# A change to a kernel

A Trainium2 kernel in raw Bass. Each change is traced through the code before it is run; then its result is given, and at the end why.

## The inputs

From the reference program:

~~~python
D_MODEL = 1024
BATCH = 1
SEQ = 512
DEPTH = 2
CHUNK = 64
Q_BLOCK = 128
HEAD_DIM = 64
ROPE_THETA = 10000.0
NORM_EPS = 1e-6
SB_HEADS = 8
SB_WIDTH = SB_HEADS * HEAD_DIM
SW_HEADS = 8
SW_KV_HEADS = 2
SW_WINDOW = 128
SW_WINDOW_CHUNKS = SW_WINDOW // CHUNK
SW_WIDTH = SW_HEADS * HEAD_DIM
SW_KV_WIDTH = SW_KV_HEADS * HEAD_DIM
DF_HEADS = 4
DF_WIDTH = DF_HEADS * 2 * HEAD_DIM
N_BRANCH = 3
IN_SPLIT_WIDTHS = (SB_WIDTH, SB_WIDTH, SB_WIDTH, SB_WIDTH,
                   SW_WIDTH, SW_KV_WIDTH, SW_KV_WIDTH, SW_WIDTH,
                   DF_WIDTH, DF_WIDTH, DF_WIDTH, DF_WIDTH,
                   N_BRANCH * D_MODEL)
IN_WIDTH = sum(IN_SPLIT_WIDTHS)
kernel_name = "hybrid_stickbreak_swa_sink_diffattn_adaln"
_drawn_inputs = setup_inputs
def setup_inputs(seed: int = 0) -> dict:
    key = jax.random.key(seed)
    ks = jax.random.split(key, 20)
    def nrm(k, shape, std):
        return jax.random.normal(k, shape, jnp.float32) * std
    return {
        "x": nrm(ks[0], (BATCH, SEQ, D_MODEL), 1.0),
        "c": nrm(ks[1], (BATCH, D_MODEL), 1.0),
        "norm_gain": 1.0 + nrm(ks[2], (DEPTH, D_MODEL), 0.01),
        "w_ada": nrm(ks[3], (DEPTH, D_MODEL, 3 * D_MODEL), 0.5 * D_MODEL ** -0.5),
        "b_ada": nrm(ks[4], (DEPTH, 3 * D_MODEL), 0.02),
        "w_in": nrm(ks[5], (DEPTH, D_MODEL, IN_WIDTH), D_MODEL ** -0.5),
        "sinks": nrm(ks[6], (DEPTH, SW_HEADS), 0.5),
        "lambda_q1": nrm(ks[7], (DEPTH, HEAD_DIM), 0.1),
        "lambda_k1": nrm(ks[8], (DEPTH, HEAD_DIM), 0.1),
        "lambda_q2": nrm(ks[9], (DEPTH, HEAD_DIM), 0.1),
        "lambda_k2": nrm(ks[10], (DEPTH, HEAD_DIM), 0.1),
        "df_subln_gain": 1.0 + nrm(ks[11], (DEPTH, 2 * HEAD_DIM), 0.01),
        "w_sb_out": nrm(ks[12], (DEPTH, SB_WIDTH, D_MODEL), SB_WIDTH ** -0.5),
        "w_sw_out": nrm(ks[13], (DEPTH, SW_WIDTH, D_MODEL), SW_WIDTH ** -0.5),
        "w_df_out": nrm(ks[14], (DEPTH, DF_WIDTH, D_MODEL), DF_WIDTH ** -0.5),
        "w_out": nrm(ks[15], (DEPTH, D_MODEL, D_MODEL), D_MODEL ** -0.5),
        "final_gain": 1.0 + nrm(ks[16], (D_MODEL,), 0.01),
    }
def setup_inputs(seed=0):
    import zlib
    import numpy as np
    out = dict(_drawn_inputs(seed))
    spreads = {}
    factors = {'norm_gain': 8.0,
     'b_ada': 3.63,
     'sinks': 8.0,
     'lambda_q1': 8.0,
     'lambda_k1': 8.0,
     'lambda_q2': 8.0,
     'lambda_k2': 8.0,
     'df_subln_gain': 8.0,
     'final_gain': 5.725}
    for name, (base, spread) in spreads.items():
        noise = np.random.default_rng([zlib.crc32(name.encode()), seed]).standard_normal(out[name].shape)
        drawn = base * np.exp(spread * noise) if base else spread * noise
        out[name] = __import__('jax').numpy.asarray(drawn.astype(out[name].dtype))
    for name, factor in factors.items():
        out[name] = (out[name] * factor).astype(out[name].dtype)
    return out
~~~

## The kernel

This version passes the check below. Parts that the changes do not touch are left out, as marked.

~~~python
import math
from contextlib import ExitStack
import numpy as np
import concourse.bass as bass
from concourse import mybir
F32 = mybir.dt.float32
F32R = mybir.dt.float32r
ALU = mybir.AluOpType
ACT = mybir.ActivationFunctionType
AX = mybir.AxisListType
P = 128
D = 1024
S = 512
DEPTH = 2
HD = 64
EPS = 1e-6
KT = D // P
QB = S // P
BW = 512
BKT = BW // P
CW = 256
SCALE = HD ** -0.5
CLIP = 30.0
# ... lines 24 to 28 left out
SB, DF, SW = 0, 1, 2
# ... lines 30 to 47 left out
    for br in range(3):
        columns(("z", br), Z_COL[br], 2)
        tiles[-4:] = [("z", 4 * br + i) + t[2:] for i, t in enumerate(tiles[-4:])]
        for half in range(2):
# ... lines 52 to 59 left out
CHUNKS, TILES = plan_chunks_and_tiles()
# ... lines 61 to 71 left out
BATCHES = ([(SB, j, i) for j in range(4) for i in range(QB)] + [(DF, j, i) for j in range(4) for i in range(QB)]
           + [(SW, g, i) for g in range(2) for i in range(QB)])
NB = len(BATCHES)
SCORE_SLOTS = (list(range(10, 26)) + list(range(26, 38)) + list(range(42, 46)) + [50, 51, 53, 54, 56, 57, 62, 64])
SCORES_AT = {s: b for b, s in enumerate(SCORE_SLOTS)}
MIX_AT = {s + 3: b for b, s in enumerate(SCORE_SLOTS)}
# ... lines 78 to 80 left out
FILLS_OF = {SB: 2, DF: 1, SW: 2}
# ... lines 82 to 104 left out
TURN, PIECE = plan_turns()
NTURN, NPIECE = len(TURN), len(PIECE)
TURNS_BEFORE = 2
ROPES = [t for t, x in enumerate(TILES) if x[0] in ("swq", "swk", "dfq", "dfk")]
COPIES = [t for t, x in enumerate(TILES) if x[0] in ("swq", "swk", "swv", "dfq", "dfk")]
SIGMOIDS = [t for t, x in enumerate(TILES) if x[0] in ("z", "g")]
TMP_USE = {t: u for u, t in enumerate(COPIES + SIGMOIDS)}
# ... lines 112 to 117 left out
SIG_NO = {t: n for n, t in enumerate(SIGMOIDS)}
def program(nc, x, c, norm_gain, w_ada, b_ada, w_in, sinks, lambda_q1, lambda_k1, lambda_q2, lambda_k2,
# ... lines 120 to 124 left out
    with ctx:
# ... lines 126 to 134 left out
        def sem(name):
            return ctx.enter_context(nc.semaphore(name))
# ... lines 137 to 141 left out
        xm = sb("xm", [P, KT, S])
        off_sbq = place[0]
        sbq = sb("sbq", [P, 4, S])
# ... lines 145 to 147 left out
        sbv = sb("sbv", [P, QB, BW])
        off_swq = place[0]
        swq = sb("swq", [P, 4, S])
        swk = sb("swk", [P, 2, S])
        swv = sb("swv", [P, QB, P])
        dfq = sb("dfq", [P, 4, S])
        dfk = sb("dfk", [P, 4, S])
        dfv = sb("dfv", [P, QB, BW])
        tmp = sb("tmp", [P, 2, S])
        off_swapped = place[0]
        swapped = sb("swapped", [P, 2, S])
# ... lines 159 to 164 left out
        rstd = sb("rstd", [P, S])
# ... lines 166 to 168 left out
        cols = sb("cols", [P, 88])
# ... lines 170 to 172 left out
        lam_in = sb("lam_in", [P, DEPTH, 4, HD], at=off_swapped)
        lam_w = sb("lam_w", [P, DEPTH, 2, HD])
        lam_s = sb("lam_s", [P, DEPTH, 2, 2])
# ... lines 176 to 187 left out
        out_rows = sb("out_rows", [P, QB, D], at=off_sbk)
# ... lines 189 to 194 left out
        c_row, ng_row, ba_row, sg_row, fg_row = 0, 8, 8 + 8 * DEPTH, 8 + 32 * DEPTH, 8 + 33 * DEPTH
        n_rows = fg_row + 8
        proj = [pb(f"proj{i}", [P, S]) for i in range(2)]
        score = [pb(f"score{i}", [P, 2, S]) for i in range(2)]
        turned = pb("turned", [P, S])
        mixed = pb("mixed", [P, S])
        raw_in = [sem(f"raw_in{i}") for i in range(2)]
        w_hi_done, w_lo_done = sem("w_hi_done"), sem("w_lo_done")
        table_in, x_in, rows_in, small_in = sem("table_in"), sem("x_in"), sem("rows_in"), sem("small_in")
        ones_set, x_turned = sem("ones_set"), sem("x_turned")
        c_exp, c_step, lam_step, lam_exp = sem("c_exp"), sem("c_step"), sem("lam_step"), sem("lam_exp")
# ... lines 206 to 210 left out
        mod_done, gate_done, gs_done, lc_done = sem("mod_done"), sem("gate_done"), sem("gs_done"), sem("lc_done")
        a_scaled, a_full, a_hi_done, a_lo_done = sem("a_scaled"), sem("a_full"), sem("a_hi_done"), sem("a_lo_done")
        m_hi_done, m_lo_done = sem("m_hi_done"), sem("m_lo_done")
        proj_done, tmp_in = sem("proj_done"), sem("tmp_in")
        swap_in = [sem(f"swap_in{i}") for i in range(2)]
        rope_cos, rope_sin, rope_done, k_twice = sem("rope_cos"), sem("rope_sin"), sem("rope_done"), sem("k_twice")
        sbq_done, sbk_done, v_done = sem("sbq_done"), sem("sbk_done"), sem("v_done")
        scores_done = sem("scores_done")
        sb_weights, df_weights, sw_weights = sem("sb_weights"), sem("df_weights"), sem("sw_weights")
        turn_done, turn_free, piece_used = sem("turn_done"), sem("turn_free"), sem("piece_used")
        mix_done, mix_kept = sem("mix_done"), sem("mix_kept")
        sb_clip, sb_exp, sb_log, sb_soft, sb_cut = (sem("sb_clip"), sem("sb_exp"), sem("sb_log"), sem("sb_soft"),
                                                    sem("sb_cut"))
        sb_scan, sb_arg, sb_cap = sem("sb_scan"), sem("sb_arg"), sem("sb_cap")
        df_mask, df_max, df_neg, df_exp = sem("df_mask"), sem("df_max"), sem("df_neg"), sem("df_exp")
        df_rec, df_lam, df_part = sem("df_rec"), sem("df_lam"), sem("df_part")
        sw_mask, sw_max, sw_neg, sw_gap = sem("sw_mask"), sem("sw_max"), sem("sw_neg"), sem("sw_gap")
# ... lines 228 to 241 stand in the diff
            kind, i, _, _ = TILES[t]
            return {
                "sbq": lambda: (sbq_done, L * 4 + i + 1),
                "sbk": lambda: (sbk_done, L * 4 + i + 1),
                "sbv": lambda: (v_done, L * 8 + i + 1),
                "dfv": lambda: (v_done, L * 8 + 4 + i + 1),
# ... lines 248 to 254 stand in the diff
            kind, i, _, _ = TILES[t]
            if kind == "swv":
                return turn_done, turn_no(L, "swv") + 1
            if kind == "z":
                return y_lo_done, L * 12 + i + 1
            if kind == "g":
                return g_done, L * 24 + i + 1
            return rope_done, L * len(ROPES) + ROPE_NO[t] + 1
        def scores_read(L, b):
            if BATCHES[b][0] == SB:
                return sb_arg, L * 16 + b + 1
            if BATCHES[b][0] == DF:
# ... lines 267 to 276 left out
        def _(sp):
# ... lines 278 to 286 left out
            def load_chunk(L, ch):
                what, at, width = CHUNKS[ch]
# ... lines 289 to 323 left out
            with sp.Fori(0, DEPTH) as L:
# ... lines 325 to 327 left out
                for n in range(KT):
                    sp.wait_ge(x_new, (L + 1) * KT)
                    sp.dma_start(x_kept[n], xm[:, n, :]).then_inc(x_out, 16)
                for ch in range(2, NC + 1):
                    if ch == NC - 2:
                        for n in range(KT):
                            sp.wait_ge(x_out, (L + 1) * 16 * KT)
                            sp.wait_ge(m_lo_done, L * KT + n + 1)
                            sp.dma_start(xm[:, n, :], x_kept[n]).then_inc(x_back[n], 16)
                    sp.wait_ge(w_lo_done, L * NC + ch - 1)
                    if ch < NC:
                        load_chunk(L, ch)
                    else:
                        load_chunk((L + 1) % DEPTH, 0)
                    for t in range(FIRST_TILE[ch - 2], LAST_TILE[ch - 2] + 1):
                        around_tile(L, t)
# ... lines 344 to 353 stand in the diff
                for i, v in enumerate((lambda_q1, lambda_k1, lambda_q2, lambda_k2)):
                    pool.dma_start(lam_in[:, l, i, :], v[l].partition_broadcast(P)).then_inc(small_in, 16)
                pool.dma_start(sink_in[:, l, :], sinks[l].partition_broadcast(P)).then_inc(small_in, 16)
                pool.dma_start(li_in[:, l, :], layer_table[l].partition_broadcast(P)).then_inc(small_in, 16)
            def add_squares(Lp):
                for n in range(1, KT - 1):
# ... lines 360 to 362 left out
                    nc.gpsimd.tensor_tensor(wts[:, 0, 1, :], wts[:, 0, 0, :] if n == 1 else wts[:, 0, 1, :],
                                            wts[:, n % 2, 0, :], ALU.add).then_inc(sq_sum, 1)
            def rope(L, t):
# ... lines 366 to 368 left out
                nc.gpsimd.tensor_tensor(tmp[:, s, :], tmp[:, s, :], cos, ALU.mult).then_inc(rope_cos, 1)
                nc.gpsimd.tensor_tensor(swapped[:, s, :], swapped[:, s, :], sin, ALU.mult).then_inc(rope_sin, 1)
# ... lines 371 to 380 left out
            def ada_piece(L, e):
# ... lines 382 to 387 left out
                nc.gpsimd.tensor_tensor(v[:, 0:4], v[:, 0:4], v[:, 4:8], ALU.add).then_inc(ada_part, 1)
                pool.wait_ge(ada_part, 2 * m - 1)
                nc.gpsimd.tensor_tensor(v[:, 0:2], v[:, 0:2], v[:, 2:4], ALU.add).then_inc(ada_part, 1)
# ... lines 391 to 393 left out
                nc.gpsimd.tensor_tensor(ada_acc[:], v[:, 0, :], v[:, 1, :], ALU.add).then_inc(ada_sum, 1)
            pool.wait_ge(c_step, 3)
            add_squares(0)
            with pool.Fori(0, DEPTH) as L:
                for k in range(KT):
                    pool.wait_ge(a_hi_done, L * KT + k + 1)
# ... lines 400 to 410 stand in the diff
                        nc.gpsimd.tensor_tensor(y_lo[:, z % 4, :], tmp[:, s, :], y_hi[:, z % 4, :].bitcast(F32),
                                                ALU.subtract).then_inc(y_lo_done, 1)
                    if t + 2 in ADA_AT:
# ... lines 414 to 416 left out
                    for n in M_SPLITS.get(t - 1, ()):
                        pool.wait_ge(m_hi_done, L * KT + n + 1)
                        nc.gpsimd.tensor_tensor(a_lo[:, n, :], xm[:, n, :], a_hi[:, n, :].bitcast(F32),
                                                ALU.subtract).then_inc(m_lo_done, 1)
                add_squares(L + 1)
        @block.tensor
        def _(pe):
            def sum_squares(Lp, first=False):
                pe.wait_ge(sq_sum, Lp * 6 + 6)
                if not first:
                    pe.wait_ge(mix_kept, Lp * NB)
# ... lines 428 to 437 left out
            for k in range(KT):
                if k >= 2:
                    pe.wait_ge(x_new, k - 1)
                for m in range(QB):
                    last = nc.tensor.transpose(proj[k % 2][:, m * P:(m + 1) * P], x_rows[:, m, k * P:(k + 1) * P],
# ... lines 443 to 445 left out
            for k in range(KT):
                pe.wait_ge(ada_first_in[k % 4], 16 * (k // 4 + 1))
                for n in range(4):
                    last = nc.tensor.matmul(score[n // 2][0:1, n % 2, :], ccol[:, 2, k:k + 1],
# ... lines 450 to 455 left out
            for n in range(16):
                if n % 8 == 0:
                    pe.wait_ge(ada_row_kept[n // 8], 1)
                last = nc.tensor.matmul(turned[:, n:n + 1], ada_row[0:1, n * P:(n + 1) * P], ones[0:1, 0:1],
                                        start=True, stop=True)
            last.then_inc(turn_done, 1)
            def first_tiles(L):
                pe.wait_ge(w_lo_done, L * NC + 1)
                pe.wait_ge(x_new, (L + 1) * KT)
                W = [w[:, 0].rearrange("p (k n) -> p k n", k=KT) for w in (w_hi, w_lo)]
                for k in range(KT):
                    pe.wait_ge(a_lo_done, L * KT + k + 1)
                    for t in range(2):
                        for term in range(3):
                            last = nc.tensor.matmul(proj[t][:], W[(0, 0, 1)[term]][:, k, t * P:(t + 1) * P],
# ... lines 471 to 474 left out
            def tile_quarter(L, t, quarter):
# ... lines 476 to 480 left out
                if kind in ("sbv", "dfv"):
                    W = [w[:, ch % 2].rearrange("p (k n) -> p k n", k=KT) for w in (w_hi, w_lo)]
                    for n in range(12 * quarter, 12 * quarter + 12):
# ... lines 484 to 486 left out
                        last = nc.tensor.matmul(bank[:, m * CW:(m + 1) * CW], act[:, k, tok:tok + P],
                                                W[(0, 1, 0)[term]][:, k, :], start=(n % 24 == 0), stop=(n % 24 == 23))
                else:
                    kts = BKT if kind == "o" else KT
                    width = CHUNKS[ch][2] if kind != "o" else 512
                    W = [w[:, ch % 2, 0:kts * width].rearrange("p (k n) -> p k n", k=kts) for w in (w_hi, w_lo)]
                    R = (y_hi, y_lo) if kind == "o" else (a_hi, a_lo)
                    per = 3 * kts // 4
                    for n in range(per * quarter, per * quarter + per):
# ... lines 496 to 500 left out
                        last = nc.tensor.matmul(bank[:], W[(0, 0, 1)[term]][:, k, part * P:(part + 1) * P],
# ... lines 502 to 505 left out
            def scores(L, b):
# ... lines 507 to 519 left out
                for half in range(2):
                    h = slice(HD * half, HD * half + HD)
                    if br == SW:
                        lo = P if i == 0 else HD
                        for pair in range(2):
                            last = nc.tensor.matmul(out_[:, half, 256 * pair + lo:256 * pair + 256],
                                                    swq[h, 2 * j + pair, q0:q0 + P],
                                                    swk[h, j, q0 - P + lo:q0 + P], start=True, stop=True)
                    else:
                        q, k = (sbq, sbk) if br == SB else (dfq, dfk)
                        last = nc.tensor.matmul(out_[:, half, 0:n], q[h, j, q0:q0 + P], k[h, j, 0:n],
                                                start=True, stop=True)
                last.then_inc(scores_done, 1)
            def turn_weights(L, b, f):
                br, j, i = BATCHES[b]
                W = wts[:, b % 2]
# ... lines 536 to 538 left out
                if br == SW:
                    blocks = [W[:, half, 256 * f + P * kk:256 * f + P * kk + P]
                              for half in range(2) for kk in range(2) if i or kk]
                else:
                    blocks = [W[:, f, P * m:P * m + P] for m in range(i + 1)]
                for n, blk in enumerate(blocks):
                    last = nc.tensor.transpose(turned[:, n * P:(n + 1) * P], blk, ident)
                last.then_inc(turn_done, 1)
            def mix(L, b, f):
                br, j, i = BATCHES[b]
                g = PIECE[(b, f)]
                W = wT[:, g % 2]
                pe.wait_ge(turn_free, turn_no(L, ("mix", b, f)) + 1)
                if f == 0:
                    if b:
                        pe.wait_ge(mix_kept, L * NB + b)
                    if br == SB and j == 0 and i == 0:
                        pe.wait_ge(v_done, L * 8 + 4)
                    if br == DF and i == 0:
                        pe.wait_ge(v_done, L * 8 + 4 + 2 * (j // 2) + 2)
                if br == SW:
                    kks = (0, 1) if i else (1,)
                    for half in range(2):
                        for x_, kk in enumerate(kks):
                            blk = half * len(kks) + x_
                            last = nc.tensor.matmul(mixed[HD * half:HD * half + HD, f * P:(f + 1) * P],
                                                    swv[:, i - 1 + kk, HD * j:HD * j + HD],
                                                    W[:, blk * P:(blk + 1) * P],
                                                    start=(x_ == 0), stop=(x_ == len(kks) - 1))
                else:
                    for m in range(i + 1):
                        if br == SB:
                            o_, v = mixed[HD * f:HD * f + HD, 0:P], sbv[:, m, P * j + HD * f:P * j + HD * f + HD]
                        else:
                            o_, v = mixed[:, 0:P], dfv[:, m, P * j:P * j + P]
                        last = nc.tensor.matmul(o_, v, W[:, m * P:(m + 1) * P], start=(m == 0), stop=(m == i))
                last.then_inc(piece_used, 1)
            with pe.Fori(0, DEPTH) as L:
                first_tiles(L)
                for t in range(2, NT):
                    b = MIX_AT.get(t)
                    fills = FILLS_OF[BATCHES[b][0]] if b is not None else 0
# ... lines 581 to 593 left out
                    if t == SWV_AT:
# ... lines 595 to 597 left out
                        for m in range(QB):
                            last = nc.tensor.transpose(turned[:, m * P:(m + 1) * P],
# ... lines 600 to 615 left out
            for n in range(KT):
# ... lines 617 to 619 left out
                for m in range(QB):
                    last = nc.tensor.transpose(proj[n % 2][:, m * P:(m + 1) * P], tmp[:, n % 2, m * P:(m + 1) * P],
                                               ident)
                last.then_inc(f_turned, 1)
        @block.scalar
        def _(act):
            def square(Lp, n):
                act.wait_ge(x_new, Lp * KT + n + 1)
                if n >= 2:
                    act.wait_ge(sq_sum, Lp * 6 + max(n - 2, 1))
                nc.scalar.activation(wts[:, n % 2, 0, :], xm[:, n, :], ACT.Square).then_inc(sq_done, 1)
            def rms(Lp):
                act.wait_ge(sq_total, Lp + 1)
                nc.scalar.activation(rstd[:], mixed[:], ACT.Ln, bias=eps, scale=1.0 / D).then_inc(ms_log, 1)
                act.wait_ge(ms_log, Lp + 1)
                nc.scalar.activation(rstd[:], rstd[:], ACT.Exp, scale=-0.5).then_inc(rstd_done, 1)
            eps = EPS
# ... lines 637 to 646 stand in the diff
                if ch >= 2:
                    act.wait_ge(proj_done, L * NT + LAST_TILE[ch - 2] + 1)
                w = KT * P if ch % NC >= NC - 2 else KT * CW
                nc.scalar.copy(w_hi[:, ch % 2, 0:w], w_raw[:, ch % 2, 0:w]).then_inc(w_hi_done, 1)
            act.wait_ge(raw_in[0], 16)
            nc.scalar.copy(w_hi[:, 0], w_raw[:, 0]).then_inc(w_hi_done, 1)
            act.wait_ge(ada_used, KT)
            nc.scalar.copy(ada_row[0:1, 0:D].rearrange("p (a n) -> p a n", a=2), score[0][0:1]
                           ).then_inc(ada_row_kept[0], 1)
            def weights_out(L, b):
                n, W = (BATCHES[b][2] + 1) * P, wts[:, b % 2]
                act.wait_ge(sb_cap, L * 16 + b + 1)
                nc.scalar.activation(W[:, :, 0:n], W[:, :, 0:n], ACT.Exp).then_inc(sb_weights, 1)
            def sigmoid(L, t):
# ... lines 661 to 675 stand in the diff
                if br == SB:
                    act.wait_ge(sb_clip, L * 16 + b + 1)
                    nc.scalar.activation(wk1[:, :, 0:n], wk1[:, :, 0:n], ACT.Exp).then_inc(sb_exp, 1)
                else:
                    act.wait_ge(df_neg, L * 16 + b - 16 + 1)
                    act.wait_ge(*weights_ready(L, b - 1))
                    for half in range(2):
                        last = nc.scalar.activation(wk1[:, half, 0:n], score[b % 2][:, half, 0:n], ACT.Exp,
                                                    bias=stat[:, b % 2, 1, half:half + 1],
                                                    accum_out=stat[:, b % 2, 2, half:half + 1])
                        last.then_inc(df_exp, 1)
# ... lines 687 to 690 left out
            def sw_exponentials(L, b):
                br, j, q = BATCHES[b]
                e, W, lo = b - 32, wts[:, b % 2], HD if q else P
                act.wait_ge(sw_neg, L * 8 + e + 1)
                act.wait_ge(turn_done, turn_no(L, ("mix", b - 2, FILLS_OF[BATCHES[b - 2][0]] - 1)) + 1)
                for hh in range(4):
                    half, pair = hh % 2, hh // 2
                    last = nc.scalar.activation(W[:, half, 256 * pair + lo:256 * pair + 256],
                                                score[b % 2][:, half, 256 * pair + lo:256 * pair + 256],
                                                ACT.Exp, bias=stat[:, b % 2, 1, hh:hh + 1],
                                                accum_out=stat[:, b % 2, 2, hh:hh + 1])
# ... lines 702 to 707 stand in the diff
                n = (4 if q else 2) * P if br == SW else (q + 1) * P
                if g >= 2:
                    act.wait_ge(piece_used, L * NPIECE + g - 1)
                act.wait_ge(turn_done, turn_no(L, ("mix", b, f)) + 1)
                nc.scalar.copy(wT[:, g % 2, 0:n], turned[:, 0:n]).then_inc(turn_free, 1)
            with act.Fori(0, DEPTH) as L:
                for k in range(KT):
                    act.wait_ge(a_full, L * KT + k + 1)
                    nc.scalar.copy(a_hi[:, k, :], wts[:, k % 2, 1, :]).then_inc(a_hi_done, 1)
                for t, (kind, i, ch, part) in enumerate(TILES):
# ... lines 718 to 723 stand in the diff
                        exponentials(L, b)
                    if fills:
                        piece(L, mb, 0)
                    if t - 1 in SIG_NO:
                        sigmoid(L, t - 1)
                    if br == SB:
                        logarithms(L, b)
                    if fills == 2:
                        piece(L, mb, 1)
                    if br == SW:
# ... lines 734 to 736 left out
                    if t + 1 in NORM_AT:
                        j = NORM_AT[t + 1]
                        act.wait_ge(mix_kept, L * NB + 32)
# ... lines 740 to 757 left out
                    if t in COPY_NO:
# ... lines 759 to 762 left out
                        nc.scalar.mul(tmp[:, u % 2, :], bank[:], SCALE if kind in ("swq", "dfq") else 1.0
                                      ).then_inc(tmp_in, 1)
                    elif kind == "sbq":
                        act.wait_ge(proj_done, L * NT + t + 1)
                        nc.scalar.mul(sbq[:, i, :], bank[:], SCALE).then_inc(sbq_done, 1)
                    elif kind == "w" and i:
                        square(L + 1, i - 1)
                    for n in M_SPLITS.get(t, ()):
                        act.wait_ge(proj_done, L * NT + slot_of("g", 23) + 1)
                        act.wait_ge(merged, L * 16 + 8 + n + 1)
# ... lines 773 to 788 stand in the diff
            nc.vector.reciprocal(ccol[:, 0, :], ccol[:, 1, :]).then_inc(c_step, 1)
            dve.wait_ge(c_step, 2)
# ... lines 791 to 796 stand in the diff
            dve.wait_ge(lam_step, 3)
            nc.vector.tensor_tensor(layer_cols[:, :, 0:1], lam_s[:, :, 0, 0:1], li_in[:, :, 0:1], ALU.subtract
                                    ).then_inc(lam_step, 1)
# ... lines 800 to 809 stand in the diff
            dve.wait_ge(ada_used, KT)
            nc.vector.tensor_copy(ada_row[0:1, D:2 * D].rearrange("p (a n) -> p a n", a=2), score[1][0:1]
                                  ).then_inc(ada_row_kept[1], 1)
            dve.wait_ge(turn_done, 2)
            nc.vector.tensor_copy(mod_next[:, 0:16], turned[:, 0:16]).then_inc(turn_free, 1)
            def split_lo(L, ch):
                dve.wait_ge(w_hi_done, L * NC + ch + 1)
                w = KT * P if ch % NC >= NC - 2 else KT * CW
                nc.vector.tensor_tensor(w_lo[:, ch % 2, 0:w], w_raw[:, ch % 2, 0:w], w_hi[:, ch % 2, 0:w].bitcast(F32),
                                        ALU.subtract).then_inc(w_lo_done, 1)
            def soften(L, b):
                br, j, q = BATCHES[b]
# ... lines 822 to 862 left out
            def softmax_with_sink(L, b):
# ... lines 864 to 869 left out
                nc.vector.tensor_tensor(st[:, 5, :], st[:, 2, :], st[:, 4, :], ALU.add).then_inc(sw_sum, 1)
# ... lines 871 to 873 left out
                nc.vector.tensor_tensor(four(W, lo), four(W, lo),
                                        by_head(st[:, 0, :]).unsqueeze(3).broadcast_to([P, 2, 2, 256 - lo]), ALU.mult
                                        ).then_inc(sw_weights, 1)
            def clip(L, t):
# ... lines 878 to 888 stand in the diff
                e = tmp[:, s, :]
                dve.wait_ge(z_sig, m)
                nc.vector.tensor_tensor(e, proj[t % 2][:], e, ALU.mult).then_inc(z_silu, 1)
                dve.wait_ge(z_silu, m)
                dve.wait_ge(mix_kept, L * NB + (16, 32, NB)[br])
                if br == DF:
                    dve.wait_ge(norm_rstd, L * 4 + j + 1)
                    nc.vector.tensor_tensor(e, e, wk2[:, j % 2, :], ALU.mult).then_inc(norm_used, 1)
                    dve.wait_ge(norm_used, L * 4 + j + 1)
                    nc.vector.scalar_tensor_tensor(out=e, in0=dfq[:, j, :], scalar=df_gain, in1=e, op0=ALU.mult,
                                                   op1=ALU.mult).then_inc(z_full, 1)
                else:
                    nc.vector.tensor_tensor(e, e, (sbq if br == SB else swq)[:, j, :], ALU.mult).then_inc(z_full, 1)
# ... lines 902 to 913 left out
            with dve.Fori(0, DEPTH) as L:
# ... lines 915 to 934 left out
                for t, (kind, i, ch, part) in enumerate(TILES):
                    b = SCORES_AT.get(t - 1)
                    if b is not None:
# ... lines 938 to 951 left out
                        else:
# ... lines 953 to 955 left out
                            nc.vector.memset(v[0:HD, :, :, 192:256], NEG).then_inc(sw_mask, 1)
                            dve.wait_ge(turn_done, turn_no(L, ("mix", b - 2, FILLS_OF[BATCHES[b - 2][0]] - 1)) + 1)
                            if q:
                                nc.vector.memset(v[HD:P, :, :, 64:128], NEG)
                            nc.vector.memset(wts[:, b % 2].rearrange("p a (b n) -> p a b n", b=2)[:, :, :, 0:HD], 0.0
                                             ).then_inc(sw_mask, 1)
                            dve.wait_ge(sw_mask, 2 * m)
                            nc.vector.tensor_reduce(by_head(st[:, 0, :]), four(sc[:], lo), AX.X, ALU.max
                                                    ).then_inc(sw_max, 1)
                            dve.wait_ge(sw_max, m)
                            nc.vector.scalar_tensor_tensor(out=st[:, 1, :], in0=st[:, 0, :], scalar=-1.0,
                                                           in1=neg_sink[:, 4 * j:4 * j + 4], op0=ALU.mult,
                                                           op1=ALU.min).then_inc(sw_neg, 1)
# ... lines 969 to 976 stand in the diff
                        gate_branch(L, t - 1)
                    if b is not None:
                        if br == SB:
                            soften(L, b)
                        elif br == DF:
# ... lines 982 to 998 stand in the diff
                                              ).then_inc(turn_free, 1)
                    if t in ADA_AT:
                        e = ADA_AT[t]
# ... lines 1002 to 1004 left out
                    if t == GATE_AT:
                        dve.wait_ge(turn_free, turn_no(L, ("ada", 7)) + 1)
                        nc.vector.tensor_tensor(mod[:, 16:24], mod_next[:, 16:24],
                                                cols[:, bass.ds(ba_row + 24 * L + 16, 8)], ALU.add
                                                ).then_inc(gate_done, 1)
                    bank = proj[t % 2]
                    if kind in ("sbk", "sbv", "dfv"):
# ... lines 1012 to 1014 left out
                        else:
                            v, cc = (sbv if kind == "sbv" else dfv), i // 2 * CW
                            nc.vector.tensor_copy(v[:, 2 * part:2 * part + 2, cc:cc + CW],
# ... lines 1018 to 1022 left out
                    elif kind == "w":
                        dve.wait_ge(gate_done, L + 1)
                        dve.wait_ge(x_back[i], (L + 1) * 16)
                        dve.wait_ge(proj_done, L * NT + t + 1)
# ... lines 1027 to 1045 stand in the diff
    inv = np.float32(1.0) / (np.float32(10000.0) ** (np.arange(0, HD, 2, dtype=np.float32) / np.float32(HD)))
    ang = inv[:, None] * np.arange(S, dtype=np.float32)[None, :]
    cos, sin = np.cos(ang), np.sin(ang)
    tables = np.concatenate([np.eye(P), below, np.where(below, 0.0, NEG), np.tile(cos, (4, 1)),
                             np.concatenate([-sin, sin, -sin, sin])], axis=1).astype(np.float32)
    first = [0.8 - 0.6 * math.exp(-0.3 * i) for i in range(DEPTH)]
# ... lines 1052 to 1068 left out
~~~

## The check

Each version is built for the chip and then run in the instruction-level simulator with its race detector on. The run must end, and the outputs must be finite and agree with the reference within bounds. A version can fail by a data race, a semaphore race, a deadlock, NaN or inf, wrong values, a read of memory that it has not written, or a refusal by the build. The simulator fills memory that was never written with NaN and refuses most reads of bytes that still belong to an earlier tile.

## Change 1, to the kernel above

~~~diff
--- before.py
+++ after.py
@@ -228,14 +228,12 @@
         sw_exp, sw_sink, sw_sum, sw_rec = sem("sw_exp"), sem("sw_sink"), sem("sw_sum"), sem("sw_rec")
         norm_sq, norm_rstd, norm_used = sem("norm_sq"), sem("norm_rstd"), sem("norm_used")
         z_silu, z_full = sem("z_silu"), sem("z_full")
-        u_in, u_exp, u_log, zu_arg, gu_arg, z_sig = (sem("u_in"), sem("u_exp"), sem("u_log"), sem("zu_arg"),
-                                                     sem("gu_arg"), sem("z_sig"))
+        u_in, u_exp, u_log, u_arg, z_sig = sem("u_in"), sem("u_exp"), sem("u_log"), sem("u_arg"), sem("z_sig")
         y_hi_done, y_lo_done = sem("y_hi_done"), sem("y_lo_done")
         g_done, o_mul, merged = sem("g_done"), sem("o_mul"), sem("merged")
         x_back = [sem(f"x_back{i}") for i in range(KT)]
         x_new, x_out = sem("x_new"), sem("x_out")
-        f_scaled, f_full, f_turned, f_kept, out_done = (sem("f_scaled"), sem("f_full"), sem("f_turned"),
-                                                        sem("f_kept"), sem("out_done"))
+        f_full, f_turned, f_kept, out_done = sem("f_full"), sem("f_turned"), sem("f_kept"), sem("out_done")
         def turn_no(L, key):
             return TURNS_BEFORE + L * NTURN + TURN[key]
         def tile_read(L, t):
@@ -248,7 +246,7 @@
                 "z": lambda: (z_silu, L * 12 + i + 1),
                 "o": lambda: (o_mul, L * 24 + i + 1),
                 "w": lambda: (x_new, (L + 1) * KT + i + 1),
-                "g": lambda: (u_in, L * 36 + SIG_NO[t] + 1),
+                "g": lambda: (u_arg, L * 36 + SIG_NO[t] + 1),
             }.get(kind, lambda: (tmp_in, L * len(COPIES) + COPY_NO[t] + 1))()
         def tmp_used(L, u):
             t = next(t for t in TMP_USE if TMP_USE[t] == u)
@@ -344,10 +342,12 @@
                     for t in range(FIRST_TILE[ch], LAST_TILE[ch] + 1) if ch < NC else ():
                         if t in ADA_AT and ADA_AT[t]:
                             load_ada(L, ADA_AT[t])
-            for m in range(QB):
-                sp.wait_ge(f_kept, KT)
-                sp.dma_start(out[0, m * P:(m + 1) * P, :], out_rows[:, m, :]).then_inc(out_done, 16)
-            sp.wait_ge(out_done, 16 * QB)
+            for half in range(2):
+                cc = slice(half * BW, (half + 1) * BW)
+                sp.wait_ge(f_kept, 4 * half + 4)
+                sp.dma_start(out[0].rearrange("(m p) d -> p m d", p=P)[:, :, cc], out_rows[:, :, cc]
+                             ).then_inc(out_done, 16)
+            sp.wait_ge(out_done, 32)
         @block.gpsimd
         def _(pool):
             for l in range(DEPTH):
@@ -400,11 +400,6 @@
                     nc.gpsimd.tensor_tensor(a_lo[:, k, :], wts[:, k % 2, 1, :], a_hi[:, k, :].bitcast(F32),
                                             ALU.subtract).then_inc(a_lo_done, 1)
                 for t, (kind, i, ch, part) in enumerate(TILES):
-                    if t - 1 in SIG_NO and TILES[t - 1][0] == "g":
-                        s, g = TMP_USE[t - 1] % 2, TILES[t - 1][1]
-                        pool.wait_ge(u_log, L * 36 + SIG_NO[t - 1] + 1)
-                        nc.gpsimd.tensor_tensor(tmp[:, s, :], tmp[:, s, :], swapped[:, s, :], ALU.subtract
-                                                ).then_inc(gu_arg, 1)
                     if t - 1 in SIG_NO and TILES[t - 1][0] == "z":
                         s, z = TMP_USE[t - 1] % 2, TILES[t - 1][1]
                         pool.wait_ge(y_hi_done, L * 12 + z + 1)
@@ -637,10 +632,10 @@
             nc.scalar.preload_act_table_set("natural_log_exp_and_others")
             act.wait_ge(turn_free, 1)
             nc.scalar.activation(ccol[:, 0, :], cols[:, c_row:c_row + 8], ACT.Exp, scale=-1.0).then_inc(c_exp, 1)
+            for n in range(KT):
+                square(0, n)
             act.wait_ge(lam_step, 2)
             nc.scalar.activation(lam_s[:, :, 1, :], lam_s[:, :, 0, :], ACT.Exp).then_inc(lam_exp, 1)
-            for n in range(KT):
-                square(0, n)
             rms(0)
             def split_hi(L, ch):
                 act.wait_ge(raw_in[ch % 2], (L * NRAW + (ch + 1) // 2 + (1 - ch % 2)) * 16)
@@ -661,15 +656,14 @@
                 kind, i, _, _ = TILES[t]
                 s, m = TMP_USE[t] % 2, L * 36 + SIG_NO[t] + 1
                 act.wait_ge(u_in, m)
-                nc.scalar.activation(swapped[:, s, :], tmp[:, s, :], ACT.Exp).then_inc(u_exp, 1)
+                nc.scalar.activation(swapped[:, s, :], tmp[:, s, :], ACT.Exp, scale=-1.0).then_inc(u_exp, 1)
                 act.wait_ge(u_exp, m)
                 nc.scalar.activation(swapped[:, s, :], swapped[:, s, :], ACT.Ln, bias=1.0).then_inc(u_log, 1)
+                act.wait_ge(u_arg, m)
                 if kind == "z":
-                    act.wait_ge(zu_arg, L * 12 + i + 1)
-                    nc.scalar.activation(tmp[:, s, :], tmp[:, s, :], ACT.Exp).then_inc(z_sig, 1)
+                    nc.scalar.activation(tmp[:, s, :], tmp[:, s, :], ACT.Exp, scale=-1.0).then_inc(z_sig, 1)
                 else:
-                    act.wait_ge(gu_arg, L * 24 + i + 1)
-                    nc.scalar.activation(sbq[:, i % 4, :], tmp[:, s, :], ACT.Exp).then_inc(g_done, 1)
+                    nc.scalar.activation(sbq[:, i % 4, :], tmp[:, s, :], ACT.Exp, scale=-1.0).then_inc(g_done, 1)
             def exponentials(L, b):
                 br, j, q = BATCHES[b]
                 n = (q + 1) * P
@@ -702,6 +696,15 @@
                     last.then_inc(sw_exp, 1)
                 act.wait_ge(sw_gap, L * 8 + e + 1)
                 nc.scalar.activation(stat[:, b % 2, 4, :], stat[:, b % 2, 3, :], ACT.Exp).then_inc(sw_sink, 1)
+            def keep_mixed(L, b):
+                br, j, q = BATCHES[b]
+                act.wait_ge(piece_used, L * NPIECE + PIECE[(b, FILLS_OF[br] - 1)] + 1)
+                if br == SW:
+                    nc.scalar.copy(swq[:, 2 * j:2 * j + 2, q * P:(q + 1) * P],
+                                   mixed[:, 0:2 * P].rearrange("p (a n) -> p a n", a=2)).then_inc(mix_kept, 1)
+                else:
+                    nc.scalar.copy((sbq if br == SB else dfq)[:, j, q * P:(q + 1) * P], mixed[:, 0:P]
+                                   ).then_inc(mix_kept, 1)
             def piece(L, b, f):
                 br, j, q = BATCHES[b]
                 g = PIECE[(b, f)]
@@ -718,6 +721,8 @@
                     b, mb = SCORES_AT.get(t - 1), MIX_AT.get(t)
                     br = BATCHES[b][0] if b is not None else None
                     fills = FILLS_OF[BATCHES[mb][0]] if mb is not None else 0
+                    if t - 1 in MIX_AT:
+                        keep_mixed(L, MIX_AT[t - 1])
                     if t - 2 in SCORES_AT and BATCHES[SCORES_AT[t - 2]][0] == SB:
                         weights_out(L, SCORES_AT[t - 2])
                     if br in (SB, DF):
@@ -773,16 +778,15 @@
                         nc.scalar.copy(a_hi[:, n, :], xm[:, n, :]).then_inc(m_hi_done, 1)
                 square(L + 1, KT - 1)
                 rms(L + 1)
+            for n in range(KT):
+                act.wait_ge(f_turned, n + 1)
+                nc.scalar.copy(out_rows[:, :, n * P:(n + 1) * P],
+                               proj[n % 2][:].rearrange("p (m n) -> p m n", m=QB)).then_inc(f_kept, 1)
         @block.vector
         def _(dve):
             nc.vector.memset(ones[:], 1.0).then_inc(ones_set, 1)
             dve.wait_ge(turn_done, 1)
             nc.vector.tensor_copy(cols[:, 0:n_rows], turned[:, 0:n_rows]).then_inc(turn_free, 1)
-            dve.wait_ge(small_in, DEPTH * 6 * 16)
-            nc.vector.tensor_tensor(lam_w[:], lam_in[:, :, 0::2, :], lam_in[:, :, 1::2, :], ALU.mult
-                                    ).then_inc(lam_step, 1)
-            dve.wait_ge(lam_step, 1)
-            nc.vector.tensor_reduce(lam_s[:, :, 0, :], lam_w[:], AX.X, ALU.add).then_inc(lam_step, 1)
             dve.wait_ge(c_exp, 1)
             nc.vector.tensor_scalar(ccol[:, 1, :], ccol[:, 0, :], 1.0, None, ALU.add).then_inc(c_step, 1)
             dve.wait_ge(c_step, 1)
@@ -791,6 +795,14 @@
             dve.wait_ge(turn_free, 1)
             nc.vector.tensor_tensor(ccol[:, 2, :], ccol[:, 0, :], cols[:, c_row:c_row + 8], ALU.mult
                                     ).then_inc(c_step, 1)
+            for k in range(KT):
+                dve.wait_ge(x_turned, k + 1)
+                nc.vector.tensor_copy(xm[:, k, :], proj[k % 2][:]).then_inc(x_new, 1)
+            dve.wait_ge(small_in, DEPTH * 6 * 16)
+            nc.vector.tensor_tensor(lam_w[:], lam_in[:, :, 0::2, :], lam_in[:, :, 1::2, :], ALU.mult
+                                    ).then_inc(lam_step, 1)
+            dve.wait_ge(lam_step, 1)
+            nc.vector.tensor_reduce(lam_s[:, :, 0, :], lam_w[:], AX.X, ALU.add).then_inc(lam_step, 1)
             dve.wait_ge(lam_exp, 1)
             nc.vector.tensor_tensor(lam_s[:, :, 0, 0:1], lam_s[:, :, 1, 1:2], lam_s[:, :, 1, 0:1], ALU.subtract
                                     ).then_inc(lam_step, 1)
@@ -800,10 +812,6 @@
             nc.vector.tensor_tensor(layer_cols[:, :, 1:2], cols[:, sg_row:fg_row].unsqueeze(2), li_in[:, :, 1:2],
                                     ALU.mult).then_inc(lam_step, 1)
             nc.vector.tensor_scalar(layer_cols[:, :, 2:10], sink_in[:], -1.0, None, ALU.mult).then_inc(lam_step, 1)
-            dve.wait_ge(c_step, 3)
-            for k in range(KT):
-                dve.wait_ge(x_turned, k + 1)
-                nc.vector.tensor_copy(xm[:, k, :], proj[k % 2][:]).then_inc(x_new, 1)
             dve.wait_ge(w_hi_done, 1)
             nc.vector.tensor_tensor(w_lo[:, 0], w_raw[:, 0], w_hi[:, 0].bitcast(F32), ALU.subtract
                                     ).then_inc(w_lo_done, 1)
@@ -878,11 +886,12 @@
                 s, u = TMP_USE[t] % 2, TMP_USE[t]
                 dve.wait_ge(*tmp_used(L, u - 2))
                 dve.wait_ge(proj_done, L * NT + t + 1)
-                nc.vector.tensor_scalar(tmp[:, s, :], proj[t % 2][:], CLIP, None, ALU.min).then_inc(u_in, 1)
-            def gate_argument(L, t):
-                s, i = TMP_USE[t] % 2, TILES[t][1]
-                dve.wait_ge(u_log, L * 36 + SIG_NO[t] + 1)
-                nc.vector.tensor_tensor(tmp[:, s, :], tmp[:, s, :], swapped[:, s, :], ALU.subtract).then_inc(zu_arg, 1)
+                nc.vector.tensor_scalar(tmp[:, s, :], proj[t % 2][:], -CLIP, None, ALU.max).then_inc(u_in, 1)
+            def softplus(L, t):
+                s, m = TMP_USE[t] % 2, L * 36 + SIG_NO[t] + 1
+                dve.wait_ge(u_log, m)
+                nc.vector.scalar_tensor_tensor(out=tmp[:, s, :], in0=proj[t % 2][:], scalar=-1.0,
+                                               in1=swapped[:, s, :], op0=ALU.mult, op1=ALU.max).then_inc(u_arg, 1)
             def gate_branch(L, t):
                 _, i, _, _ = TILES[t]
                 s, br, j, m = TMP_USE[t] % 2, i // 4, i % 4, L * 12 + i + 1
@@ -969,8 +978,8 @@
                             dve.wait_ge(sw_neg, m)
                             nc.vector.tensor_tensor(st[:, 3, :], st[:, 1, :], neg_sink[:, 4 * j:4 * j + 4],
                                                     ALU.subtract).then_inc(sw_gap, 1)
-                    if t - 1 in SIG_NO and TILES[t - 1][0] == "z":
-                        gate_argument(L, t - 1)
+                    if t - 1 in SIG_NO:
+                        softplus(L, t - 1)
                     if t in SPLIT_LO_AT:
                         split_lo(L, SPLIT_LO_AT[t])
                     if t - 1 in SIG_NO and TILES[t - 1][0] == "z":
@@ -982,17 +991,6 @@
                             softmax_difference(L, b)
                         else:
                             softmax_with_sink(L, b)
-                    if t in MIX_AT:
-                        mb = MIX_AT[t]
-                        br, j, q = BATCHES[mb]
-                        dve.wait_ge(piece_used, L * NPIECE + PIECE[(mb, FILLS_OF[br] - 1)] + 1)
-                        if br == SW:
-                            nc.vector.tensor_copy(swq[:, 2 * j:2 * j + 2, q * P:(q + 1) * P],
-                                                  mixed[:, 0:2 * P].rearrange("p (a n) -> p a n", a=2)
-                                                  ).then_inc(mix_kept, 1)
-                        else:
-                            nc.vector.tensor_copy((sbq if br == SB else dfq)[:, j, q * P:(q + 1) * P], mixed[:, 0:P]
-                                                  ).then_inc(mix_kept, 1)
                     if t == SWV_AT:
                         dve.wait_ge(turn_done, turn_no(L, "swv") + 1)
                         nc.vector.tensor_copy(swv[:], turned[:].rearrange("p (m n) -> p m n", m=QB)
@@ -1027,19 +1025,12 @@
                         nc.vector.scalar_tensor_tensor(out=xm[:, i, :], in0=bank[:], scalar=mod[:, 16 + i:17 + i],
                                                        in1=xm[:, i, :], op0=ALU.mult, op1=ALU.add).then_inc(x_new, 1)
             dve.wait_ge(rstd_done, DEPTH + 1)
-            for n in range(KT + 1):
-                if n < KT:
-                    if n >= 2:
-                        dve.wait_ge(f_turned, n - 1)
-                    nc.vector.tensor_tensor(swapped[:, n % 2, :], xm[:, n, :], rstd[:], ALU.mult).then_inc(f_scaled, 1)
-                    dve.wait_ge(f_scaled, n + 1)
-                    nc.vector.tensor_scalar(tmp[:, n % 2, :], swapped[:, n % 2, :],
-                                            cols[:, fg_row + n:fg_row + n + 1], None, ALU.mult).then_inc(f_full, 1)
-                if n >= 1:
-                    k = n - 1
-                    dve.wait_ge(f_turned, k + 1)
-                    nc.vector.tensor_copy(out_rows[:, :, k * P:(k + 1) * P],
-                                          proj[k % 2][:].rearrange("p (m n) -> p m n", m=QB)).then_inc(f_kept, 1)
+            for n in range(KT):
+                if n >= 2:
+                    dve.wait_ge(f_turned, n - 1)
+                nc.vector.scalar_tensor_tensor(out=tmp[:, n % 2, :], in0=xm[:, n, :],
+                                               scalar=cols[:, fg_row + n:fg_row + n + 1], in1=rstd[:],
+                                               op0=ALU.mult, op1=ALU.mult).then_inc(f_full, 1)
 def shape_tables():
     q, k = np.arange(P)[:, None], np.arange(P)[None, :]
     below = (k < q)
~~~

### Trace

1. Hunks in order.
- Semaphores: `zu_arg` and `gu_arg` merge into `u_arg`; `f_scaled` goes.
- `tile_read` for "g": `u_arg` replaces `u_in`, same count.
- Sync tail: two column-half DMAs of `out_rows`, waits `f_kept` 4 and 8, `out_done` 32.
- GpSimd: the "g" subtract into `tmp` is removed.
- ScalarE prologue: `square(0, n)` moves ahead of the `lam_s` Exp.
- `sigmoid`: `scale=-1.0` on both Exp, one wait on `u_arg`.
- New ScalarE `keep_mixed`: PSUM `mixed` to `swq`/`sbq`/`dfq`, increments `mix_kept`.
- Its call, when `t - 1 in MIX_AT`.
- ScalarE tail: `proj[n % 2]` to `out_rows`, increments `f_kept`.
- VectorE prologue: the `lam_in`/`lam_w` block moves behind the `xm` copies; `dve.wait_ge(c_step, 3)` goes.
- `clip` becomes `max(x, -CLIP)`; `softplus` reads `proj[t % 2]` and `swapped`, writes `tmp`.
- `softplus` is called for "z" and "g".
- The VectorE `mixed` copy is removed.
- VectorE tail: one `scalar_tensor_tensor` into `tmp[:, n % 2, :]`.

2. Sigmoid arithmetic. With c = max(x, -30): `swapped` = ln(1 + e^(-c)), `tmp` = max(-x, `swapped`), result exp(-`tmp`). At x = 0: ln 2, result 0.5. At x = 5: 0.00672, result 0.9933. At x = -40: max(40, 30) = 40, result e^(-40). The largest exponential is e^30, finite. The values match sigmoid.

3. `u_arg` count. `softplus` runs once per entry of `SIGMOIDS` (12 z and 24 g, 36, matching `L * 36`), in tile order, on VectorE alone. Waits: m = 1 for the first, 36 for the last of layer 0, 72 at the end. `softplus` waits `u_log >= m`, after the first Exp read `tmp` (`act.wait_ge(u_exp, m)`). `proj_done` was waited in `clip` on the same engine. The later read of `proj` is covered by the `tile_read` change for "g" and by `z_silu` for "z". One PSUM input and one SBUF input on VectorE is legal.

4. Cycle through the later bank release? TensorE tile t+2 needs `u_arg` of tile t, issued in VectorE iteration t+1, which needs `u_log` from ScalarE iteration t+1. Ahead of `sigmoid` there stand `keep_mixed`, `weights_out`, `exponentials` and `piece(L, mb, 0)`, which need TensorE work of slot t+1 or earlier. The "z" tiles already had this chain through `zu_arg`. No cycle shows; the TensorE order inside a slot is in lines left out.

5. The removed GpSimd block took `pool.wait_ge(u_log, ...)` with it. A later `rope` write of `swapped` follows `tmp_used`, whose "g" value `g_done` now follows `u_arg`. Closed.

6. Moved `lam_in` read. The buffer is `lam_in = sb("lam_in", [P, DEPTH, 4, HD], at=off_swapped)`, an alias of `swapped`. Its read still waits `small_in >= 2 * 6 * 16 = 192`. The first `swapped` writes come inside the layer loop, behind `w_lo_done`, which VectorE increments after the `lam` block, where `dve.wait_ge(lam_step, 1)` has seen the read complete. Ordered.

7. Prologue cycle? ScalarE: `c_exp`, squares (need `x_new` n+1 and `sq_sum`), then `lam_step >= 2`. VectorE: `c_step` to 3, `xm` copies (need `x_turned`), `lam_step` 1 and 2, wait `lam_exp`. GpSimd: `c_step >= 3`, then `add_squares(0)`. `x_new` comes before anything that needs `lam_exp`, so the chain ends. The dropped `c_step >= 3` wait stood between a write of `ccol[:, 2, :]` and copies `proj` to `xm`: disjoint by name. Whether `xm` aliases another tensor is in lines left out.

8. `keep_mixed` counts. Batch 0: scores at slot 10, mix at 13, keep in ScalarE iteration 14. `mix` of batch 1 at slot 14 waits `mix_kept >= 1`. The keep stands first in iteration 14 and needs only `piece_used` from slot 13, fed by `piece` in iteration 13. Batch 20: scores 30, mix 33, keep 34. Batch 39: mix 67, keep 68. 40 increments per layer, `NB` = 40, one engine. ScalarE's own `act.wait_ge(mix_kept, L * NB + 32)`: batch 31 scores at 45, keep at 49; `NORM_AT` is left out, but TensorE and the norm already depended on mix 48.

9. Step 8 needs one refinement: a norm wait in iteration 48 exactly would now precede the keep on the same queue and hang. The lines that define `NORM_AT` are left out.

10. Does the write into the query buffer race its TensorE read? `sbq[:, j, q*P:(q+1)*P]` was read by `scores(L, b)`, which precedes `mix` on TensorE. The Trainium skill, "PSUM — Partial Sum Buffer", states that matmuls start and complete in program order, so `piece_used` covers the read. The earlier ScalarE write (`sbq_done`) precedes those scores. Readers in `gate_branch` wait `mix_kept >= (16, 32, NB)[br]`: z tiles now see the increment one slot later, on ScalarE, at the head of its iteration, before the `sigmoid` they also need.

11. Is `mixed` shared with another engine during the copy? The next `mix` waits `mix_kept`; `sum_squares` waits `mix_kept >= Lp * NB`. Batch 0 has no such wait (`if b:`), but its hazard is the `rms` read, unchanged. VectorE no longer touches the bank. The "g" sigmoid write of `sbq[:, i % 4, :]` follows the z reads that followed all SB keeps.

12. What did the removed VectorE wait on `piece_used` also protect? It told VectorE that turn and mix of batch mb had finished. Writes to `wts[:, b % 2]` in iteration `SCORE + 1` concern batch b-2, whose mix at slot `SCORE(b-2) + 3` is that same iteration, and the removed wait stood after `soften` in it. So it never covered that hazard; the SW path shows its own `dve.wait_ge(turn_done, ...)`. The bodies of `soften` and `softmax_difference` are left out.

13. Tail. n = 0, 1: VectorE writes `tmp[:, 0]`, `tmp[:, 1]` after `rstd_done >= 3`, which follows `x_new` for all eight tiles through `square`. n = 2 waits `f_turned >= 1`; n = 7 waits 6. (x · gain) · rstd equals the old product. Both inputs and the pointer scalar start at partition 0. ScalarE copy n waits `f_turned >= n + 1` and increments `f_kept` to n+1, the same sequence as before, so TensorE's bank reuse wait (left out) holds its meaning. `f_full` counts 1 to 8 as before.

14. Output DMA. Half 0 covers columns 0:512, blocks n = 0..3, `f_kept >= 4`; half 1 covers 512:1024, `f_kept >= 8`. ScalarE writes to columns 512 and up are disjoint from the first DMA's read. Shapes are [128, 4, 512] on both sides, partition in dim 0. Two DMAs give 32, and the wait is on the full sum. `out_rows` aliases `off_sbk`, whose readers finished before the final `rms`.

15. Weighing. No printed line gives a certain fault. The riskiest new access is `softplus` reading `proj[t % 2]` for "g" tiles, closed by `"g": lambda: (u_arg, ...)`; next is `keep_mixed`, closed by its `piece_used` wait. Residual risks are a hang at the norm wait (step 9) and an ordering lost with the removed waits. The forecast is a pass.

Verdict before the run: it passes the check (chance of passing: 72 in 100).

### Result

The version passed the check.

## Why change 1 passed

A near version failed with a data race:

~~~text
PsumBankConflict: PSUM bank conflict (core 0): PE WRITE(mixed) and the earlier DVE READ(mixed) both use PSUM bank 7, partitions 0-31, and nothing orders them: the earlier instruction is DVE instruction #333 and engine PE is only synchronized with DVE instructions through #331.
Prior Instruction I-13655 : DVE TensorCopy wait:S[piece_used]>=R[DVE_tmp_13652] out=[dt.float32@dfq_61_set+1280:[[2048, 128], [1, 128]]] in=[dt.float32@mixed_set:[[512, 128], [1, 128]]]  update:S[mix_kept]++1
[cut]
~~~

From that version to this one (the hunks that bear on the fault; one other is left out):

~~~diff
--- before.py
+++ after.py
@@ -545,8 +545,7 @@
                 W = wT[:, g % 2]
                 pe.wait_ge(turn_free, turn_no(L, ("mix", b, f)) + 1)
-                half_bank = mixed[:, 256 * (b % 2):256 * (b % 2) + 256]
                 if f == 0:
-                    if b >= 2:
-                        pe.wait_ge(mix_kept, L * NB + b - 1)
+                    if b:
+                        pe.wait_ge(mix_kept, L * NB + b)
                     if br == SB and j == 0 and i == 0:
                         pe.wait_ge(v_done, L * 8 + 4)
@@ -558,5 +557,5 @@
                         for x_, kk in enumerate(kks):
                             blk = half * len(kks) + x_
-                            last = nc.tensor.matmul(half_bank[HD * half:HD * half + HD, f * P:(f + 1) * P],
+                            last = nc.tensor.matmul(mixed[HD * half:HD * half + HD, f * P:(f + 1) * P],
                                                     swv[:, i - 1 + kk, HD * j:HD * j + HD],
                                                     W[:, blk * P:(blk + 1) * P],
@@ -565,7 +564,7 @@
                     for m in range(i + 1):
                         if br == SB:
-                            o_, v = half_bank[HD * f:HD * f + HD, 0:P], sbv[:, m, P * j + HD * f:P * j + HD * f + HD]
+                            o_, v = mixed[HD * f:HD * f + HD, 0:P], sbv[:, m, P * j + HD * f:P * j + HD * f + HD]
                         else:
-                            o_, v = half_bank[:, 0:P], dfv[:, m, P * j:P * j + P]
+                            o_, v = mixed[:, 0:P], dfv[:, m, P * j:P * j + P]
                         last = nc.tensor.matmul(o_, v, W[:, m * P:(m + 1) * P], start=(m == 0), stop=(m == i))
                 last.then_inc(piece_used, 1)
@@ -698,4 +697,13 @@
                 act.wait_ge(sw_gap, L * 8 + e + 1)
                 nc.scalar.activation(stat[:, b % 2, 4, :], stat[:, b % 2, 3, :], ACT.Exp).then_inc(sw_sink, 1)
+            def keep_mixed(L, b):
+                br, j, q = BATCHES[b]
+                act.wait_ge(piece_used, L * NPIECE + PIECE[(b, FILLS_OF[br] - 1)] + 1)
+                if br == SW:
+                    nc.scalar.copy(swq[:, 2 * j:2 * j + 2, q * P:(q + 1) * P],
+                                   mixed[:, 0:2 * P].rearrange("p (a n) -> p a n", a=2)).then_inc(mix_kept, 1)
+                else:
+                    nc.scalar.copy((sbq if br == SB else dfq)[:, j, q * P:(q + 1) * P], mixed[:, 0:P]
+                                   ).then_inc(mix_kept, 1)
             def piece(L, b, f):
                 br, j, q = BATCHES[b]
@@ -982,16 +992,4 @@
                         else:
                             softmax_with_sink(L, b)
-                    if t in MIX_AT:
-                        mb = MIX_AT[t]
-                        br, j, q = BATCHES[mb]
-                        at = 256 * (mb % 2)
-                        dve.wait_ge(piece_used, L * NPIECE + PIECE[(mb, FILLS_OF[br] - 1)] + 1)
-                        if br == SW:
-                            nc.vector.tensor_copy(swq[:, 2 * j:2 * j + 2, q * P:(q + 1) * P],
-                                                  mixed[:, at:at + 2 * P].rearrange("p (a n) -> p a n", a=2)
-                                                  ).then_inc(mix_kept, 1)
-                        else:
-                            nc.vector.tensor_copy((sbq if br == SB else dfq)[:, j, q * P:(q + 1) * P], mixed[:, at:at + P]
-                                                  ).then_inc(mix_kept, 1)
                     if t == SWV_AT:
                         dve.wait_ge(turn_done, turn_no(L, "swv") + 1)
~~~

The most exposed place is the PSUM tile `mixed`, whose evacuation moved from VectorE to ScalarE and one slot later. It is `[P, S]`, 512 fp32 values, one 2 KiB bank. The deciding rule comes from the Trainium skill, "PSUM — Partial Sum Buffer": two engines on one bank and quadrant collide even at disjoint columns, so the guard goes by bank.

Two waits alternate the engines. `keep_mixed` waits on `piece_used` for the last fill of batch b. The first matmul of the next `mix` stands behind `pe.wait_ge(mix_kept, L * NB + b)`, an unchanged line that counts every earlier copy, whichever engine made it.

The near version split the bank as `half_bank = mixed[:, 256 * (b % 2):256 * (b % 2) + 256]` and waited only for `L * NB + b - 1`, the copy of batch b-2. The message shows the result: I-13655 copies `mixed` into `dfq` at offset 1280 = 2·512 + 2·128, so j = 2, q = 2, batch 26, columns 0:128. The TensorE write is likely `mix` of batch 27 into columns 256:384, which waited for `L * NB + 26`, met by batch 25. On a chip the skill page gives a collision error and wrong reads (not run).

The trace in hindsight. Steps 10 and 11 decided it: the `piece_used` wait and "The next `mix` waits `mix_kept`", the line the near version weakened. Step 3 closed the later `proj` read.

Step 5 is false in "write of `swapped` follows `tmp_used`, whose "g" value": `TMP_USE` numbers `COPIES + SIGMOIDS`, so no copy tile's u - 2 is a "g" tile. Within a layer the writer at risk is the Exp of sigmoid u+2, behind ScalarE's own `act.wait_ge(u_arg, m)`; the waits ahead of the next layer's `rope` writes are in lines left out.

Step 12 is false in "is that same iteration" and "never covered that hazard" for batches 28, 29 and 32 to 39, where `SCORE_SLOTS` has gaps: batch 28 writes in iteration 43 and batch 26 mixes at slot 39, so the removed wait did stand ahead of those writes.

Steps 4, 7, 9, 12 and 13 rested on left-out lines; step 6 assumed what precedes the first `swapped` write. The pass settles, for the simulator, the hang of step 9, the cycle of step 4 and the removed waits.

To carry over. When the copy out of a reused PSUM tile moves to another engine or slot, check that the next matmul into that bank waits for the copy of the immediately preceding batch. Disjoint column halves of one bank do not allow that wait to be relaxed.
